# Rescheduling the last local-attention heads around the end of the second projection pass and the start of the output projection

A Trainium2 kernel in Tile, reviewed for correctness before it was run.

## The reference

~~~python
import jax, jax.numpy as jnp
from jax import lax
import numpy as np
D_MODEL = 2048
BATCH = 1
SEQ = 1024
DEPTH = 1
DEC_BATCH = 1
DEC_SEQ = 256
PAST_LEN = 128
HEAD_DIM = 128
N_HEADS_A = 8
N_KV_A = 2
N_HEADS_B = 8
D_A = N_HEADS_A * HEAD_DIM
D_KV_A = N_KV_A * HEAD_DIM
D_B = N_HEADS_B * HEAD_DIM
D_MIX = D_A + D_B
D_IN = D_A + 2 * D_KV_A + D_A + 4 * D_B
N_META = 16
GRID_W = 64
WIN_R_MAX = 8
WIN_C = 16
Q_BLOCK = 128
ROPE_THETA = 10000.0
EPS = 1e-6
kernel_name = "hymba_gqa_natten_encoder"
def rms_norm(x, w):
    xf = x.astype(jnp.float32)
    y = xf * lax.rsqrt(jnp.mean(xf * xf, axis=-1, keepdims=True) + EPS)
    return (y * w.astype(jnp.float32)).astype(x.dtype)
def split_points():
    sizes = [D_A, D_KV_A, D_KV_A, D_A, D_B, D_B, D_B, D_B]
    pts, acc = [], 0
    for s in sizes[:-1]:
        acc += s
        pts.append(acc)
    return pts
def axial_rope_tables(n_tok):
    t = jnp.arange(n_tok, dtype=jnp.int32)
    row = jnp.concatenate([jnp.full((N_META,), -1, jnp.int32), t // GRID_W]).astype(jnp.float32)
    col = jnp.concatenate([jnp.arange(N_META, dtype=jnp.int32), t % GRID_W]).astype(jnp.float32)
    half = HEAD_DIM // 2
    inv_freq = ROPE_THETA ** (-jnp.arange(0, half, 2, dtype=jnp.float32) / half)
    ang_r = row[:, None] * inv_freq[None, :]
    ang_c = col[:, None] * inv_freq[None, :]
    return (jnp.cos(ang_r), jnp.sin(ang_r), jnp.cos(ang_c), jnp.sin(ang_c))
def _rotate(x, cos, sin):
    x1, x2 = jnp.split(x, 2, axis=-1)
    c = cos[None, :, None, :]
    s = sin[None, :, None, :]
    return jnp.concatenate([x1 * c - x2 * s, x1 * s + x2 * c], axis=-1)
def apply_axial_rope(x, tabs):
    cr, sr, cc, sc = tabs
    xr, xc = jnp.split(x.astype(jnp.float32), 2, axis=-1)
    return jnp.concatenate([_rotate(xr, cr, sr), _rotate(xc, cc, sc)], axis=-1).astype(x.dtype)
def global_gqa(q, k, v):
    B, N = q.shape[0], q.shape[1]
    G = N_HEADS_A // N_KV_A
    scale = HEAD_DIM ** -0.5
    def attend(qb):
        L = qb.shape[1]
        qg = qb.reshape(B, L, N_KV_A, G, HEAD_DIM)
        s = jnp.einsum('blkgd,bskd->bkgls', qg, k).astype(jnp.float32) * scale
        p = jax.nn.softmax(s, axis=-1).astype(v.dtype)
        o = jnp.einsum('bkgls,bskd->blkgd', p, v)
        return o.reshape(B, L, D_A)
    o_meta = attend(q[:, :N_META])
    S = N - N_META
    nb = S // Q_BLOCK
    q_blocks = q[:, N_META:].reshape(B, nb, Q_BLOCK, N_HEADS_A, HEAD_DIM).transpose(1, 0, 2, 3, 4)
    o_real = lax.map(attend, q_blocks)
    o_real = o_real.transpose(1, 0, 2, 3).reshape(B, S, D_A)
    return jnp.concatenate([o_meta, o_real], axis=1)
def neighbourhood_tables(n_tok):
    rows = n_tok // GRID_W
    kr = min(WIN_R_MAX, rows)
    t = jnp.arange(n_tok, dtype=jnp.int32)
    r = t // GRID_W
    c = t % GRID_W
    r0 = jnp.clip(r - kr // 2, 0, rows - kr)
    c0 = jnp.clip(c - WIN_C // 2, 0, GRID_W - WIN_C)
    kr_idx = r0[:, None] + jnp.arange(kr, dtype=jnp.int32)[None, :]
    kc_idx = c0[:, None] + jnp.arange(WIN_C, dtype=jnp.int32)[None, :]
    key_idx = (kr_idx[:, :, None] * GRID_W + kc_idx[:, None, :]).reshape(n_tok, kr * WIN_C)
    off_r = kr_idx - r[:, None] + (WIN_R_MAX - 1)
    off_c = kc_idx - c[:, None] + (WIN_C - 1)
    bias_idx = (off_r[:, :, None] * (2 * WIN_C - 1) + off_c[:, None, :]).reshape(n_tok, kr * WIN_C)
    return key_idx, bias_idx
def neighbourhood_attention(q, k, v, rpb):
    B, N, H, Dh = q.shape
    S = N - N_META
    key_idx, bias_idx = neighbourhood_tables(S)
    W = key_idx.shape[1]
    rpb_flat = rpb.reshape(H, -1).astype(jnp.float32)
    scale = Dh ** -0.5
    qm, km, vm = q[:, :N_META], k[:, :N_META], v[:, :N_META]
    kx, vx = k[:, N_META:], v[:, N_META:]
    sm = jnp.einsum('bqhd,bkhd->bhqk', qm, km).astype(jnp.float32) * scale
    o_meta = jnp.einsum('bhqk,bkhd->bqhd', jax.nn.softmax(sm, axis=-1).astype(v.dtype), vm)
    def attend(args):
        qb, kidx, bidx = args
        kg = kx[:, kidx]
        vg = vx[:, kidx]
        s_win = jnp.einsum('bqhd,bqwhd->bhqw', qb, kg).astype(jnp.float32) * scale + rpb_flat[:, bidx][None]
        s_meta = jnp.einsum('bqhd,bkhd->bhqk', qb, km).astype(jnp.float32) * scale
        p = jax.nn.softmax(jnp.concatenate([s_meta, s_win], axis=-1), axis=-1).astype(v.dtype)
        return (jnp.einsum('bhqk,bkhd->bqhd', p[..., :N_META], vm)
                + jnp.einsum('bhqw,bqwhd->bqhd', p[..., N_META:], vg))
    nb = S // Q_BLOCK
    q_blocks = q[:, N_META:].reshape(B, nb, Q_BLOCK, H, Dh).transpose(1, 0, 2, 3, 4)
    o_real = lax.map(attend, (q_blocks, key_idx.reshape(nb, Q_BLOCK, W), bias_idx.reshape(nb, Q_BLOCK, W)))
    o_real = o_real.transpose(1, 0, 2, 3, 4).reshape(B, S, H * Dh)
    return jnp.concatenate([o_meta.reshape(B, N_META, H * Dh), o_real], axis=1)
def encoder_layer(h, norm_w, w_in, q_norm_a, k_norm_a, q_norm_b, k_norm_b, rpb, w_out, rope_tabs):
    B, N, _ = h.shape
    u = rms_norm(h, norm_w) @ w_in.astype(h.dtype)
    qa, ka, va, za, qb, kb, vb, zb = jnp.split(u, split_points(), axis=-1)
    qa = apply_axial_rope(rms_norm(qa.reshape(B, N, N_HEADS_A, HEAD_DIM), q_norm_a), rope_tabs)
    ka = apply_axial_rope(rms_norm(ka.reshape(B, N, N_KV_A, HEAD_DIM), k_norm_a), rope_tabs)
    va = va.reshape(B, N, N_KV_A, HEAD_DIM)
    ya = global_gqa(qa, ka, va) * jax.nn.silu(za)
    qb = rms_norm(qb.reshape(B, N, N_HEADS_B, HEAD_DIM), q_norm_b)
    kb = rms_norm(kb.reshape(B, N, N_HEADS_B, HEAD_DIM), k_norm_b)
    vb = vb.reshape(B, N, N_HEADS_B, HEAD_DIM)
    yb = neighbourhood_attention(qb, kb, vb, rpb) * jax.nn.silu(zb)
    y = jnp.concatenate([ya, yb], axis=-1) @ w_out.astype(h.dtype)
    return h + y
def setup_inputs(seed: int = 0) -> dict:
    key = jax.random.key(seed)
    ks = jax.random.split(key, 12)
    f32 = jnp.float32
    return {
        "x_prompt": jax.random.normal(ks[0], (BATCH, SEQ, D_MODEL), f32),
        "x_sample": jax.random.normal(ks[1], (DEC_BATCH, DEC_SEQ, D_MODEL), f32),
        "meta_tokens": jax.random.normal(ks[2], (N_META, D_MODEL), f32),
        "norm_w": 1.0 + 0.02 * jax.random.normal(ks[3], (DEPTH, D_MODEL), f32),
        "w_in": jax.random.normal(ks[4], (DEPTH, D_MODEL, D_IN), f32) * D_MODEL ** -0.5,
        "q_norm_a": 1.0 + 0.02 * jax.random.normal(ks[5], (DEPTH, HEAD_DIM), f32),
        "k_norm_a": 1.0 + 0.02 * jax.random.normal(ks[6], (DEPTH, HEAD_DIM), f32),
        "q_norm_b": 1.0 + 0.02 * jax.random.normal(ks[7], (DEPTH, HEAD_DIM), f32),
        "k_norm_b": 1.0 + 0.02 * jax.random.normal(ks[8], (DEPTH, HEAD_DIM), f32),
        "rpb": 0.1 * jax.random.normal(ks[9], (DEPTH, N_HEADS_B, 2 * WIN_R_MAX - 1, 2 * WIN_C - 1), f32),
        "w_out": jax.random.normal(ks[10], (DEPTH, D_MIX, D_MODEL), f32) * D_MIX ** -0.5,
    }
def reference(x_prompt, x_sample, meta_tokens, norm_w, w_in, q_norm_a, k_norm_a, q_norm_b, k_norm_b, rpb, w_out):
    def encode(x):
        B, S, _ = x.shape
        meta = jnp.broadcast_to(meta_tokens.astype(x.dtype)[None], (B, N_META, D_MODEL))
        h = jnp.concatenate([meta, x], axis=1)
        tabs = axial_rope_tables(S)
        for l in range(DEPTH):
            h = encoder_layer(h, norm_w[l], w_in[l], q_norm_a[l], k_norm_a[l],
                              q_norm_b[l], k_norm_b[l], rpb[l], w_out[l], tabs)
        return h[:, N_META:]
    y_prompt = encode(x_prompt)
    y_sample = encode(x_sample)
    return (y_prompt, y_sample)
_drawn_inputs = setup_inputs
def setup_inputs(seed=0):
    import zlib
    import numpy as np
    out = dict(_drawn_inputs(seed))
    spreads = {}
    factors = {'norm_w': 8.0,
     'q_norm_a': 8.0,
     'k_norm_a': 8.0,
     'q_norm_b': 8.0,
     'k_norm_b': 8.0,
     'rpb': 8.0}
    for name, (base, spread) in spreads.items():
        noise = np.random.default_rng([zlib.crc32(name.encode()), seed]).standard_normal(out[name].shape)
        drawn = base * np.exp(spread * noise) if base else spread * noise
        out[name] = __import__('jax').numpy.asarray(drawn.astype(out[name].dtype))
    for name, factor in factors.items():
        out[name] = (out[name] * factor).astype(out[name].dtype)
    return out
~~~

## The kernel before

This version passed the check below.

Parts that the change does not touch are left out, as marked.

~~~python
from contextlib import ExitStack
import numpy as np
import concourse.bacc as bacc
import concourse.bass as bass
import concourse.bass_isa as bass_isa
import concourse.tile as tile
from concourse import mybir
from concourse.bass_utils import run_bass_kernel_spmd
from concourse.masks import make_identity
F32 = mybir.dt.float32
F32R = mybir.dt.float32r
AF = mybir.ActivationFunctionType
ALU = mybir.AluOpType
RED = bass_isa.ReduceOp
PSUM = bass.MemoryType.PSUM
DRAM = bass.MemoryType.DRAM
P = 128
DM = 2048
KT = 16
NMETA = 16
M3 = 3 * NMETA
ML = 4 * NMETA
NS = 256
NP = 1024
# ... lines 25 to 27 left out
NB = 512
NT2 = 272
NX = 560
ALIGN = 128
NH = 8
EPS = 1e-6
SCALE = 128 ** -0.5
NEG = -1e30
QB = 256
WIN0 = (0, 1, 3, 4)
HALF = 192
WTYPE = (0, 1, 1, 2)
FILL = 1
WCH = 4
LAG = 6
TH = (NP + NS) // 2
NT = TH // P
FB = 512
FH = DM // 2
QA, KA, VA, ZA, QB_, KB, VB, ZB = 0, 8, 10, 12, 20, 28, 36, 44
AGAIN = {KA, VA, ZA} | {a + h for a in (QB_, KB, VB, ZB) for h in range(4, 8)}
class Kern:
    def __init__(self, tc, io):
        self.tc, self.nc, self.io = tc, tc.nc, io
    def split(self, hi, lo, full):
        nc = self.nc
        self.hi = nc.scalar.copy(hi, full).ins
        return nc.vector.tensor_tensor(out=lo, in0=full, in1=hi.bitcast(F32), op=ALU.subtract).ins
    def rsqrt(self, ms, n):
        nc = self.nc
        l = self.ev.tile([P, n], F32, tag="ev", name="rs_l")
        nc.scalar.activation(l[:], ms, AF.Ln)
        r0 = self.ev.tile([P, n], F32, tag="ev", name="rs_r0")
# ... lines 61 to 65 left out
    def start_chunk(self, T):
        self.xs, self.xraw = {}, {}
        self.scale = self.rb, self.eb = [self.one.tile([P, T], F32, tag=n, name=n) for n in ("rb", "eb")]
    def load_x(self, kt):
        if kt < KT and kt not in self.xraw:
            r = self.xr.tile([P, T1], F32, tag="xr", name="xr")
# ... lines 72 to 80 left out
    def get_x(self, kt):
        nc = self.nc
        if kt not in self.xs:
# ... lines 84 to 86 left out
            t = self.x.tile([P, 2, T1], F32R, tag="x", name="x", align_bytes=ALIGN)
# ... lines 88 to 102 left out
    def load_x2(self, kt):
# ... lines 104 to 106 left out
        for i in range(2):
            r = self.xr.tile([P, T1], F32, tag="xr", name="xq")
# ... lines 109 to 111 left out
    def square_x2(self, kt, rs):
        nc, n = self.nc, T2 // 2
        rb = self.scale2[0]
        for i, r in enumerate(rs):
            c = rb[:, n * i:n * i + n]
            with self.tc.issue_after(self.lasthi):
                nc.scalar.activation(c if kt == 0 else r, r, AF.Square, scale=DM ** -0.5)
            if kt:
                with self.tc.issue_after(self.lastsplit):
                    nc.vector.tensor_tensor(out=c, in0=c, in1=r, op=ALU.add)
        if kt == KT - 1:
            self.token_scale(*self.scale2, T2)
    def load_all_x(self):
        nc = self.nc
        for kt in range(KT):
            w = self.nw[:, kt:kt + 1]
            self.xs[kt] = []
            ta = self.x.tile([P, 2, NB], F32R, tag="xa", name="x", align_bytes=ALIGN)
            tb = self.xb.tile([P, NX], F32R, tag="xb", name="xb", align_bytes=ALIGN)
            o = 0
            for h, l in ((ta[:, 0], ta[:, 1]), (tb[:, :NT2], tb[:, NX - NT2:])):
                r, n = l.bitcast(F32), l.shape[1]
                with self.tc.issue_after(self.early):
                    nc.sync.dma_start(r, self.x2d[kt][:, o:o + n])
                nc.scalar.activation(h, r, AF.Copy, scale=w)
# ... lines 137 to 150 left out
    def strips(self, jobs, getx):
        nc, tc = self.nc, self.tc
        out = [[pool.tile([P, 512], F32, tag=tag, name="pp") for pool, tag in pools] for _, _, pools in jobs]
        for c in range(KT // WCH):
            ws = []
            for s, _, _ in jobs:
                with tc.high_priority(offset=self.woff):
                    w = self.raw.tile([P, WCH, P], F32, tag="raw", name="wr")
                    single = self.projected == 2 and c == 0 and not self.second
                    for i in range(0, WCH, 1 if single else WCH):
                        e = i + (1 if single else WCH)
                        self.lastw = nc.sync.dma_start(w[:, i:e], self.io["w_in"][s][:, c * WCH + i:c * WCH + e, :]).ins
                    wh = self.w.tile([P, WCH, P], F32R, tag="wh", name="wh")
                    wl = self.w.tile([P, WCH, P], F32R, tag="wl", name="wl")
                    if self.second and s not in AGAIN:
                        nc.sync.dma_start(wl[:].bitcast(F32), self.wld[s][:, c * WCH:(c + 1) * WCH, :])
                        nc.scalar.copy(wh[:], w[:])
                    else:
                        for i in range(0, WCH, 1 if single else WCH):
                            e = i + (1 if single else WCH)
                            self.lastsplit = self.split(wh[:, i:e], wl[:, i:e], w[:, i:e])
                            self.lasthi = self.hi
                ws.append((wh, wl))
                if not self.second and s not in AGAIN:
                    nc.sync.dma_start(self.wld[s][:, c * WCH:(c + 1) * WCH, :], wl[:].bitcast(F32))
            for b in range(len(jobs[0][1])):
                for k in range(WCH):
                    kt = c * WCH + k
                    xh, xl = getx(kt)[b]
                    first, last = kt == 0, kt == KT - 1
                    for (wh, wl), ps, (_, blocks, _) in zip(ws, out, jobs):
                        p, n = ps[b], blocks[b][1]
                        nc.tensor.matmul(p[:, :n], wh[:, k, :], xh[:, :n], start=first, stop=False)
                        nc.tensor.matmul(p[:, :n], wh[:, k, :], xl[:, :n], start=False, stop=False)
                        nc.tensor.matmul(p[:, :n], wl[:, k, :], xh[:, :n], start=False, stop=last)
        return out
    def qk_evac(self, ps, o, n, wc, rope, segs, full=None):
        nc = self.nc
        ms = self.ev.tile([P, n], F32, tag="ev", name="ms")
        nc.scalar.activation(ms[:], ps[:, :n], AF.Square, scale=P ** -0.5)
        m2 = self.ev.tile([P, n], F32, tag="ev", name="m2")
        nc.gpsimd.partition_all_reduce(m2[:], ms[:], P, RED.add)
        nc.vector.tensor_tensor(out=m2[:], in0=m2[:], in1=self.eb[:, o:o + n], op=ALU.add)
        if rope is not None:
            t = self.ev.tile([P, n], F32, tag="ev", name="t")
            nc.scalar.activation(t[:], ps[:, :n], AF.Copy, scale=wc)
            ts = self.ev.tile([P, n], F32, tag="ev", name="ts")
# ... lines 198 to 214 left out
    def v_rows(self, ps, o, n):
        vt = self.ev.tile([P, n], F32, tag="ev", name="vt")
        self.nc.vector.tensor_tensor(out=vt[:], in0=ps[:, :n], in1=self.rb[:, o:o + n], op=ALU.mult)
        return vt
    def v_turn(self, vt, offs, m=P):
        tp = self.tp.tile([P, 4, P], F32, tag="tp", name="tp")
        for i, o in enumerate(offs):
            self.nc.tensor.transpose(tp[:m, i, :], vt[:, o:o + m], self.ident[:])
        return tp[:m, :len(offs), :]
    def z_evac(self, ps, o, n, segs):
        nc = self.nc
        z = self.ev.tile([P, n], F32, tag="ev", name="z")
        nc.vector.tensor_tensor(out=z[:], in0=ps[:, :n], in1=self.rb[:, o:o + n], op=ALU.mult)
        a = self.ev.tile([P, n], F32, tag="ev", name="za")
# ... lines 229 to 235 left out
    def meta_scores(self, pm, meta, qh, ql, scale):
        nc = self.nc
        nc.tensor.matmul(pm[:ML + M3], meta, qh, start=True, stop=False)
        nc.tensor.matmul(pm[:ML + M3], meta, ql, start=False, stop=True)
        sm, sl = (self.sm.tile([M3, QB], F32, tag=n, name=n) for n in ("Sm", "Sl"))
        nc.scalar.activation(sl[:], pm[ML:ML + M3], AF.Copy, scale=scale)
        nc.vector.scalar_tensor_tensor(out=sm[:], in0=pm[:M3], scalar=scale, in1=sl[:], op0=ALU.mult, op1=ALU.add)
        return sm
    def all_max(self, m1, sm):
        nc = self.nc
        nc.vector.tensor_tensor(out=m1[:NMETA], in0=m1[:NMETA], in1=sm[:NMETA], op=ALU.max)
        ma = self.t.tile([P, QB], F32, tag="t", name="ma")
        nc.gpsimd.partition_all_reduce(ma[:], m1[:], P, RED.max)
        return ma
    def meta_probs(self, sm, ma, es):
# ... lines 251 to 258 left out
    def all_sum(self, a1, sm):
        nc = self.nc
        nc.vector.tensor_tensor(out=a1[:NMETA], in0=a1[:NMETA], in1=sm[:NMETA], op=ALU.add)
        tot = self.t.tile([P, QB], F32, tag="t", name="tot")
        nc.gpsimd.partition_all_reduce(tot[:], a1[:], P, RED.add)
        return tot
    def put_y(self, po, tot, zs, ydst):
        nc = self.nc
        r = self.t.tile([P, QB], F32, tag="t", name="r")
# ... lines 268 to 271 left out
        y = self.y.tile([P, QB], F32, tag="y", name="y")
# ... lines 273 to 279 left out
    def attend(self, q, zs, keys, meta, vals, vmeta, ydst):
# ... lines 281 to 283 left out
        S = []
        mx = None
        for p in range(nt // 2):
            ps = self.sp.tile([P, 2, QB], F32, tag="sp", name="sp")
            for i in range(2):
                kh, kl = keys[2 * p + i]
                nc.tensor.matmul(ps[:, i, :], kh, qh, start=True, stop=False)
                nc.tensor.matmul(ps[:, i, :], kh, ql, start=False, stop=False)
                nc.tensor.matmul(ps[:, i, :], kl, qh, start=False, stop=True)
            s = self.s.tile([P, 2, QB], F32, tag="S", name="S")
            nc.scalar.copy(s[:], ps[:])
            S.append(s)
            if p == 1:
                mx = self.mx.tile([P, 2, QB], F32, tag="mx", name="mx")
                nc.vector.tensor_tensor(out=mx[:], in0=S[0][:], in1=ps[:], op=ALU.max)
            elif p > 1:
                nc.vector.tensor_tensor(out=mx[:], in0=mx[:], in1=ps[:], op=ALU.max)
        pm = self.sp.tile([P, 2, QB], F32, tag="sp", name="sm_ps")
        sm = self.meta_scores(pm[:, 0, :], meta, qh, ql, 1.0)
        src = S[0] if mx is None else mx
        m1 = self.t.tile([P, QB], F32, tag="t", name="m1")
        nc.vector.tensor_tensor(out=m1[:], in0=src[:, 0, :], in1=src[:, 1, :], op=ALU.max)
        ma = self.all_max(m1, sm)
        mb = ma[:].unsqueeze(1).to_broadcast([P, 2, QB])
        for p in range(nt // 2):
# ... lines 309 to 311 left out
            if p == 1:
                acc = self.mx.tile([P, 2, QB], F32, tag="mx", name="acc")
# ... lines 314 to 318 left out
        a1 = self.t.tile([P, QB], F32, tag="t", name="a1")
        nc.vector.tensor_tensor(out=a1[:], in0=src[:, 0, :], in1=src[:, 1, :], op=ALU.add)
        tot = self.all_sum(a1, sm)
        po = self.op.tile([P, QB], F32, tag="po", name="po")
        for j in range(nt):
            p, i = divmod(j, 2)
            if i == 0:
                ph = self.ph.tile([P, 2, QB], F32R, tag="ph", name="ph", align_bytes=ALIGN)
                pl = self.ph.tile([P, 2, QB], F32R, tag="pl", name="pl", align_bytes=ALIGN)
                self.split(ph[:], pl[:], S[p][:])
            vh, vl = vals[j]
            nc.tensor.matmul(po[:], vh, ph[:, i, :], start=j == 0, stop=False)
            nc.tensor.matmul(po[:], vl, ph[:, i, :], start=False, stop=False)
            nc.tensor.matmul(po[:], vh, pl[:, i, :], start=False, stop=False)
        nc.tensor.matmul(po[:], vmeta, pm3[:], start=False, stop=True)
        self.put_y(po, tot, zs, ydst)
    def attend_sample(self, q, zs, k, km, vals, vmeta, tab, ydst):
        nc = self.nc
        ps = self.sp.tile([P, 2, QB], F32, tag="sp", name="sp")
        ps = ps[:].rearrange("p a b -> p (a b)")
        for i in range(2):
            nc.tensor.matmul(ps[:, HALF * i:HALF * i + HALF], k[:, P * i:P * i + P], q[:, 64 * i:64 * i + HALF], start=True, stop=True)
        pm = self.sp.tile([P, 2, QB], F32, tag="sp", name="sm_ps")
        nc.tensor.matmul(pm[:M3, 0, :], km, q, start=True, stop=True)
        sm = self.sm.tile([M3, QB], F32, tag="Sm", name="Sm")
        nc.scalar.activation(sm[:], pm[:M3, 0, :], AF.Copy, scale=SCALE)
        s = self.s.tile([P, 2, QB], F32, tag="S", name="S")
# ... lines 346 to 348 left out
        def ap(t, off, dims):
            return bass.AP(t.tensor, t.offset + off, [list(t.ap[0])] + dims)
        def gather(name, op):
            m = self.t.tile([P, QB], F32, tag="t", name=name)
            nc.vector.tensor_copy(ap(m[:], 0, [[192, 2], [1, 64]]), ap(s, 0, [[320, 2], [1, 64]]))
            nc.vector.tensor_tensor(out=m[:, 64:192], in0=s[:, 64:192], in1=s[:, 192:320], op=op)
            return m
        ma = self.all_max(gather("m1", ALU.max), sm)
        v = ap(s, 0, [[HALF, 2], [1, HALF]])
        nc.vector.tensor_tensor(out=v, in0=v, in1=ap(ma[:], 0, [[64, 2], [1, HALF]]), op=ALU.subtract)
# ... lines 359 to 361 left out
        po = self.op.tile([P, QB], F32, tag="po", name="po")
        nc.tensor.matmul(po[:], vmeta, pm3[:], start=True, stop=False)
        for i in range(2):
            nc.tensor.matmul(po[:, 64 * i:64 * i + HALF], vals[:, i, :], s[:, HALF * i:HALF * i + HALF], start=False, stop=i == 1)
        self.put_y(po, tot, zs, ydst)
    def attend_strip(self, q, qf, zs, k, meta, vals, vmeta, tab, w, ydst):
# ... lines 368 to 371 left out
        pa = self.sp.tile([P, 2, QB], F32, tag="sp", name="sp")
        pb = self.sp.tile([P, 2, QB], F32, tag="sp", name="sp")
        sa = self.s.tile([P, 2, QB], F32, tag="S", name="S")
        sb = self.s.tile([P, 2, QB], F32, tag="S", name="S")
# ... lines 376 to 378 left out
        for t in (0, 3, 1, 2):
            a, e = groups[t]
            dst = part(pa, pb, t)
            o = 256 * t + 32 * WIN0[w]
            nc.tensor.matmul(dst, k[:, o:o + P], qfv[:, a:e, :], start=True, stop=True)
            if t == 3:
                sm = self.meta_scores(pa[:, 256:], meta, qv[:, 0], qv[:, 1], SCALE)
# ... lines 386 to 389 left out
        def ap(t, off, dims):
            return bass.AP(t.tensor, t.offset + off, [list(t.ap[0])] + dims)
        def gather(name, op):
            m = self.t.tile([P, QB], F32, tag="t", name=name)
# ... lines 394 to 397 left out
            return m
        ma = self.all_max(gather("m1", ALU.max), sm)
        nc.vector.tensor_tensor(out=sa[:, :256], in0=sa[:, :256], in1=ma[:], op=ALU.subtract)
        nc.scalar.activation(sa[:, :256], sa[:, :256], AF.Exp)
# ... lines 402 to 406 left out
        po = self.op.tile([P, QB], F32, tag="po", name="po")
        nc.tensor.matmul(po[:], vmeta, pm3[:], start=True, stop=False)
        for t in (0, 3, 1, 2):
            a, e = groups[t]
            nc.tensor.matmul(po[:, 64 * a:64 * e], vals[:, t, :], part(sa, sb, t), start=False, stop=t == 2)
        self.put_y(po, tot, zs, ydst)
    def bias_table(self, h, name, shape):
        tab = self.tab.tile([P, *shape], F32, tag="bt", name=name)
        with self.tc.issue_after(self.lastw):
            self.nc.sync.dma_start(tab[:], self.io[name][h])
        return tab
    def rows_out(self, vt, n, dst, o):
        nc = self.nc
        for a in range(0, n, 4 * P):
            offs = range(a, min(n, a + 4 * P), P)
            full = [x for x in offs if x + P <= n]
            t = self.ev.tile([P, 4, P], F32, tag="ev", name="vl")
            tp = self.tp.tile([P, 4, P], F32, tag="tp", name="tp")
            for i, x in enumerate(offs):
                m = min(P, n - x)
                nc.tensor.transpose(tp[:m, i, :], vt[:, x:x + m], self.ident[:])
            f = len(full)
            nc.scalar.copy(t[:, :f, :], tp[:, :f, :])
            nc.sync.dma_start(dst[o + a:o + a + P * f].rearrange("(t p) d -> p t d", p=P), t[:, :f, :])
            if f < len(offs):
                m = n - offs[f]
                t = self.ev.tile([m, P], F32, tag="ev", name="vl")
                nc.scalar.copy(t[:], tp[:m, f, :])
                nc.sync.dma_start(dst[o + n - m:o + n], t[:])
    def copy_km(self, k):
        km = self.k.tile([P, 8, NMETA], F32R, tag="km", name="km")[:, :7]
# ... lines 438 to 443 left out
    def meta_tiles(self):
        self.npm = 0
        self.pms = [self.mt.tile([P, QB], F32R, tag=f"Pm{i}", name="Pm") for i in range(2)]
        self.vm3 = self.mt.tile([P, P], F32R, tag="vm", name="vm3")
        for t in (*self.pms, self.vm3):
            self.nc.gpsimd.memset(t[:].bitcast(F32), 0.0)
    def project(self, *parts):
        if not self.second:
            self.projected += len(parts)
            if self.projected > 18:
                next(self.sums, None)
            kt = self.projected - 33
            for i in [i for i in self.xsq if i < kt]:
                self.square_x2(i, self.xsq.pop(i))
            if 0 <= kt < KT:
                with self.tc.issue_after(self.lastw):
                    self.xsq[kt] = self.load_x2(kt)
            if self.projected == 48:
# ... lines 462 to 465 left out
    def w_sums(self):
# ... lines 467 to 469 left out
        for k in range(8):
            for o in range(0, FH, FB):
                q = {}
                for n, j, c in (("12", k, FH + o), ("11", k, o), ("22", 8 + k, FH + o), ("21", 8 + k, o)):
                    r = self.xr.tile([P, FB], F32, tag="xr", name="wq")
                    nc.sync.dma_start(r[:], w[:, j, c:c + FB])
                    q[n] = r[:]
                yield
                with self.tc.issue_after(self.lastsplit):
                    sub(q["11"], q["12"], q["11"])
                    sub(q["12"], q["22"], q["12"])
                    sub(q["22"], q["22"], q["11"])
                    sub(q["21"], q["22"], q["21"])
                for n, p in (("11", 5), ("12", 7), ("22", 6), ("21", 4)):
                    nc.sync.dma_start(self.td[p][:, k, o:o + FB], q[n])
                yield
    def chunk1(self):
        nc, io = self.nc, self.io
        self.woff, self.second, self.projected, self.sums = 0, False, 0, self.w_sums()
        self.scale2 = [self.one2.tile([P, T2], F32, tag=n, name=n) for n in ("rb2", "eb2")]
        self.xsq = {}
# ... lines 491 to 493 left out
        rope = self.tab.tile([P, 2, T1], F32, tag="bt", name="rope")
        ct, st = rope[:, 0, :], rope[:, 1, :]
        B0, BQ = (0, T1), (0, NS + C1P)
        PM = NS + C1P
        def kb_strip(s, g, wc):
            kf = self.k.tile([P, T1], F32, tag="k1", name="kcf")
            def evac(ps):
                self.qk_evac(ps[0], 0, T1, wc, None, [], kf[:])
                nc.sync.dma_start(self.kfd[g][:], kf[:, NS:])
                km = self.k.tile([P, 8, NMETA], F32, tag="km", name="kmf")[:, :3]
# ... lines 504 to 506 left out
        def qb_strip(s, h, wc):
            q = self.s.tile([P, 2, QB], F32, tag="S", name="qs")
# ... lines 509 to 515 left out
        def k_strip(s, g, wc, rope):
            kt_ = self.k.tile([P, 2, T1], F32R, tag="k1", name="kc1")
# ... lines 518 to 522 left out
        def v_strip(s, g):
            loc = g > 1
            vs = self.v.tile([P, 2 if loc else 4, P], F32 if loc else F32R, tag="v0", name="vs")
            vm = self.v.tile([NMETA, 2, P], F32R, tag="vm1", name="vm")
# ... lines 527 to 538 left out
        def q_strip(s, h, wc, rope):
            q = self.s.tile([P, 2, QB], F32R, tag="S", name="qs")
            def evac(ps):
                o, n = BQ
                qp = [self.ev.tile([P, C1P], F32R, tag="ev", name="qp") for _ in range(2)]
# ... lines 544 to 549 left out
        def z_strip(s, h):
            z = self.mx.tile([P, QB], F32, tag="mx", name="zs")
            def evac(ps):
                zp = self.ev.tile([P, C1P], F32, tag="ev", name="zp")
# ... lines 554 to 590 left out
    def chunk2(self):
# ... lines 592 to 595 left out
        rope = self.tab.tile([P, 2, T2], F32, tag="bt", name="rope2")
# ... lines 597 to 599 left out
        BL = [(0, NB), (NB, T2 - NB)]
        def k_first(g):
            t = self.k.tile([P, 2 * NP + 2 * NMETA], F32R, tag="k1", name="kf", align_bytes=ALIGN)
# ... lines 603 to 619 left out
        def v_tiles(g):
            h, l = (self.v.tile([P, 8, P], F32R, tag=f"v{i}", name="va", align_bytes=ALIGN) for i in range(2))
# ... lines 622 to 625 left out
        def v_windows(h):
            v = []
            for i in range(2):
                t = self.v.tile([P, 8, P], F32, tag=f"v{i}", name="vw", align_bytes=ALIGN)
# ... lines 630 to 634 left out
        def q_strip(s, h, wc, rope):
            q = self.q.tile([P, 2, NP], F32R, tag="q", name="q", align_bytes=ALIGN)
# ... lines 637 to 643 left out
        def z_strip(s, h):
            z = self.z.tile([P, NP], F32, tag="z", name="z")
# ... lines 646 to 656 left out
        def z_late(s, dst):
            def evac(ps):
                for p, (o, n) in zip(ps, BL):
                    zt = self.ev.tile([P, n], F32, tag="ev", name="zt")
# ... lines 661 to 663 left out
        def k_load(g):
            k = self.k.tile([P, NP + NMETA], F32, tag="k1", name="kfull", align_bytes=ALIGN)
# ... lines 666 to 668 left out
            km = self.k.tile([P, 8, NMETA], F32R, tag="km", name="km")[:, :7]
# ... lines 670 to 673 left out
        def q_load(h):
            qf = self.qf.tile([P, NP], F32, tag="qf", name="qfull")
            nc.sync.dma_start(qf[:, :C1P], self.qfd[h][:])
            nc.sync.dma_start(qf[:, C1P:], self.q2d[h][:])
            q = self.q.tile([P, 2, NP], F32R, tag="q", name="q", align_bytes=ALIGN)
            self.split(q[:, 0, :], q[:, 1, :], qf[:])
            return q, qf
        def z_load(h):
            z = self.z.tile([P, NP], F32, tag="z", name="z")
            nc.sync.dma_start(z[:], self.zd[h][:])
            return z
        def strips_of(t):
            return t.rearrange("p (g r) -> p g r", g=4)
        def run_block(h, b, q, z, k, v, tab):
            k, km = k
            v, vm = v
            if tab is not None:
                c = slice(64 * b, 64 * b + 64)
                q, qf = q
                self.attend_strip(q, qf, strips_of(z[:])[:, :, c], k, km, v[b], vm[:], tab, b,
                                  self.yd[1][:, b // 2:NP // P:2, h - 8, 64 * (b % 2):64 * (b % 2) + 64])
                return
            c = slice(QB * b, QB * b + QB)
            keys = [(k[:, 0, o:o + P], k[:, 1, o:o + P]) for o in range(0, NP, P)]
            self.attend(q[:, :, c], z[:, c], keys, km, v, vm[:], self.yd[0][:, 2 * b:2 * b + 2, h, :])
        def run(h, q, z, k, v, tab):
            for b in range(4):
                run_block(h, b, q, z, k, v, tab)
        def local_blocks():
            def load(h):
                k, v = k_load(2 + h), v_windows(h)
                tab, q, z = self.bias_table(h, "bt", (3, 384)), q_load(8 + h), z_load(8 + h)
                return q, z, k, v, tab
            tiles = load(0)
            for h in range(NH):
                for b in range(4):
                    run_block(8 + h, b, *tiles)
                    if b == 3 and h + 1 < NH:
                        tiles = load(h + 1)
                    yield
        pr = self.project
        kw, qw, kwb, qwb = (self.nqkw[:, i:i + 1] for i in (1, 0, 3, 2))
        late = []
        for h in range(NH):
            late += [v_rows_of(VB + h, 2 + h), qk_late(KB + h, kwb, self.k2d[2 + h]), qk_late(QB_ + h, qwb, self.q2d[8 + h]),
                     z_late(ZB + h, self.zd[8 + h])]
        def fill(n):
            for _ in range(min(n, len(late))):
                pr(late.pop(0))
        for g in range(2):
            if g == 0:
                k, _ = pr(k_strip(KA, 0, kw, True), v_rows_of(VA, 0))
            else:
                k, = pr(k_strip(KA + g, g, kw, True))
                pr(v_rows_of(VA + g, g))
            v = v_tiles(g)
            for h in range(4 * g, 4 * g + 4):
                z, = pr(z_strip(ZA + h, h) + (((self.sp, "sp"),) if h == 0 else ()))
                q, = pr(q_strip(QA + h, h, qw, True))
                run(h, q, z, k, v, None)
                fill(FILL)
        self.blocks = local_blocks()
        n, done = len(late), 0
        for i in range(n):
            fill(1)
            while done < 4 * (NH - 1) and done * n < 4 * (NH - 1) * (i + 1):
                next(self.blocks)
                done += 1
    def in_order(self, traced):
        cur = self.nc.cur_bb.bb.instructions
        last = {}
        for n, i in enumerate(cur):
            if n >= traced and i.engine in last:
                self.tc.add_manual_dep(i, last[i.engine], mybir.DependencyInfo(
                    mybir.DependencyClass.NoSync, mybir.DependencyReason.DATA), reason="in_order")
            last[i.engine] = i.name
        return len(cur)
    def y_load(self, p, t):
        def half(i, h):
            r = self.yr.tile([P, 8, P], F32, tag="yr", name="yr")
            self.nc.sync.dma_start(r[:], self.yd[i][:, NT * h + t])
            return r[:]
        if p in (1, 2):
            los = [self.w.tile([P, WCH, P], F32R, tag="wl", name="yl") for _ in range(2)]
            for i, l in enumerate(los):
                self.lasty = self.nc.sync.dma_start(l[:].bitcast(F32), self.yd[p - 1][:, t, WCH * i:WCH * i + WCH]).ins
            return los
        return [half(*x) for x in {7: [(0, 0), (0, 1)], 5: [(0, 1), (1, 1)], 6: [(0, 0)], 3: [(1, 0)], 4: [(1, 1)]}[p]]
    def y_operand(self, p, t, r):
        nc = self.nc
        if p in (1, 2):
            his, los, full = [], r, [l[:].bitcast(F32) for l in r]
            for l, f in zip(los, full):
                his.append(self.w.tile([P, WCH, P], F32R, tag="wh", name="yh"))
                self.split(his[-1][:], l[:], f)
            return his, los
# ... lines 770 to 779 left out
        for i in range(2):
            his.append(self.w.tile([P, WCH, P], F32R, tag="wh", name="yh"))
            los.append(self.w.tile([P, WCH, P], F32R, tag="wl", name="yl"))
            self.split(his[i][:], los[i][:], v[:, WCH * i:WCH * i + WCH])
        return his, los
    def w_load(self, p, j):
        b, k = divmod(j, 8)
        src = {1: (0, 0), 2: (8, 0), 3: (8, FH)}.get(p)
        r = self.xb.tile([P, FB], F32, tag="xb", name="ww", align_bytes=ALIGN)[:]
        if src is None:
            self.nc.sync.dma_start(r, self.td[p][:, k, FB * b:FB * b + FB])
        else:
            self.nc.sync.dma_start(r, self.io["w_out"][:, src[0] + k, src[1] + FB * b:][:, :FB])
        return r
    def w_operand(self, r):
        w = self.x.tile([P, 2, FB], F32R, tag="xa", name="wm", align_bytes=ALIGN)
        self.split(w[:, 0, :], w[:, 1, :], r)
        return w
    def x_load(self, p, t, b):
        if p not in (2, 7, 3, 4):
            return None
        o = self.ob.tile([P, FB], F32, tag="o", name="o")
        c, h = {2: (0, 0), 7: (1, 1), 3: (1, 0), 4: (0, 1)}[p]
        self.nc.sync.dma_start(o[:], self.io["xr"][:, NT * h + t, FH * c + FB * b:][:, :FB])
        return o
    def products(self, ws, y):
        nc = self.nc
        ps = self.pq.tile([P, FB], F32, tag="pq", name="pq")
        for k in range(8):
            wh, wl = ws[k][:, 0, :], ws[k][:, 1, :]
            yh, yl = (a[k // WCH][:, k % WCH, :] for a in y)
            nc.tensor.matmul(ps[:], yh, wh, start=k == 0, stop=False)
            nc.tensor.matmul(ps[:], yh, wl, start=False, stop=False)
            nc.tensor.matmul(ps[:], yl, wh, start=False, stop=k == 7)
        return ps[:]
    def out_sums(self, p, i, ps, o):
        nc = self.nc
        def add(out, a, b, op=ALU.add):
            nc.vector.tensor_tensor(out=out, in0=a, in1=b, op=op)
        if p == 1:
            self.U[i] = (self.us if i < 8 else self.raw).tile([P, FB], F32, tag="u" if i < 8 else "raw", name="u")
            nc.scalar.copy(self.U[i][:], ps)
            return None
        if p == 5:
            self.V[i] = self.vs.tile([P, FB], F32, tag="v", name="v")
            nc.scalar.copy(self.V[i][:], ps)
            return None
        u = self.U[i][:]
        if p == 6:
            add(u, ps, u)
            add(self.V[i][:], self.V[i][:], u)
            return None
        if p in (2, 4):
            add(o[:], o[:], u)
            add(o[:], o[:], ps, ALU.add if p == 2 else ALU.subtract)
            return o
        add(o[:], o[:], self.V[i][:])
        add(o[:], ps, o[:])
        if p == 7:
            add(u, ps, u)
        return o
    def store(self, o, p, t, b):
        c, h = {2: (0, 0), 7: (1, 1), 3: (1, 0), 4: (0, 1)}[p]
        self.nc.sync.dma_start(self.io["y"][:, NT * h + t, FH * c + FB * b:][:, :FB], o[:])
    def outproj(self, end_attention):
        self.U, self.V = {}, {}
        order = (1, 2, 5, 6, 7, 3, 4)
        N = 2 * NT * len(order)
        def step(n):
            q, r = divmod(n, 2 * NT)
            return order[q], *divmod(r, 2)
        def tile_of(m):
            return order[m // NT], m % NT
        M = NT * len(order)
        yr, ys, wr, ws, x, out = {}, {}, {}, {}, {}, {}
        def load_y(m):
            if m < M and m not in yr:
                yr[m] = self.y_load(*tile_of(m))
        def make_y(m):
# ... lines 859 to 876 left out
        for n in range(N):
            p, t, b = step(n)
            q, m = n // (2 * NT), n // 2
            if n == 2 * NT - 1:
                for _ in self.blocks:
                    pass
            if n == 2 * NT:
                end_attention()
                traced = len(self.nc.cur_bb.bb.instructions)
            if n - 2 in out:
                self.store(out.pop(n - 2), *step(n - 2))
            last = t == NT - 1
            if NT - 3 <= t < NT - 1:
                with self.tc.issue_after(self.lasty):
                    for j in range(4):
                        load_w(q + 1, 8 * (t - NT + 3) + 4 * b + j)
            if q:
                for i in (n, n + 1, n + 2):
                    if i < N and i not in x:
                        x[i] = self.x_load(*step(i))
            direct = m + 1 < 2 * NT
            if direct:
                (load_y, make_y)[b](m + 1)
            elif m + 2 < M:
                load_y(m + 2)
            if b == 0 and not direct:
                make_y(m + 1)
            ps = self.products([ws[q, 8 * b + k] for k in range(8)], ys[m])
            if last:
                for k in range(8):
                    make_w(q + 1, 8 * b + k)
            o = self.out_sums(p, 2 * t + b, ps, x.pop(n, None))
            if o:
                out[n] = o
            if 2 < n < 2 * NT:
                next(self.blocks, None)
            if traced:
                traced = self.in_order(traced)
        for n in sorted(out):
            self.store(out[n], *step(n))
    def build(self):
        tc, nc, io = self.tc, self.nc, self.io
        self.woff = 300
        nc.scalar.preload_act_table_set("natural_log_exp_and_others")
        with tc.tile_pool(name="dr", bufs=1, space=DRAM) as dp, tc.tile_pool(name="const", bufs=1) as cp, \
                tc.tile_pool(name="raw", bufs=3) as self.raw, tc.tile_pool(name="w", bufs=4) as self.w:
            self.kd = [dp.tile([P, 2, NMETA + C1P], F32, name=f"kd{g}") for g in range(2)]
            self.kfd = [dp.tile([P, NMETA + C1P], F32, name=f"kfd{g}") for g in range(10)]
            self.vn = [dp.tile([NP, P], F32, name=f"vn{g}") for g in range(10)]
            self.vmd = [dp.tile([M3, P], F32, name=f"vmd{g}") for g in range(10)]
            self.qd = [dp.tile([P, 2, C1P], F32, name=f"qd{h}") for h in range(8)]
            self.qfd = [dp.tile([P, C1P], F32, name=f"qfd{h}") for h in range(16)]
            self.zd = [dp.tile([P, NP], F32, name=f"zd{h}") for h in range(16)]
            self.k2d = [dp.tile([P, T2], F32, name=f"k2d{g}") for g in range(10)]
            self.q2d = [dp.tile([P, T2], F32, name=f"q2d{h}") for h in range(16)]
            self.yd = [dp.tile([P, 2 * NT, 8, P], F32, name=f"yd{i}") for i in range(2)]
            self.x2d = [dp.tile([P, T2], F32, name=f"x2d{k}") for k in range(KT)]
            self.wld = [dp.tile([P, KT, P], F32, name=f"wld{c}") for c in range(52)]
            self.td = {p: dp.tile([P, 8, FH], F32, name=f"td{p}") for p in (5, 6, 7, 4)}
            self.ident = cp.tile([P, P], F32, name="ident")
            make_identity(nc, self.ident)
            self.nw = cp.tile([P, KT], F32, name="nw")
            self.nqkw = cp.tile([P, 4], F32, name="nqkw")
            self.qkw = cp.tile([P, 4], F32, name="qkw")
            with ExitStack() as ps, ExitStack() as es_y:
                def pool(stack, name, bufs, **kw):
                    setattr(self, name, stack.enter_context(tc.tile_pool(name=name, bufs=bufs, **kw)))
# ... lines 944 to 948 left out
                self.pad.tile([P, 24], F32, name="pad")
# ... lines 950 to 954 left out
                raw = self.raw
                with ExitStack() as es_1:
                    pool(es_1, "x", 16, side="right")
                    for name, bufs in (("raw", 5), ("tab", 1), ("k", 1), ("v", 1), *work, ("y", 2), ("one", 1), ("ev", 9), ("xr", 10)):
# ... lines 959 to 971 left out
                def end_attention():
                    es_attn.close()
                    for name, bufs in (("yr", 4), ("ysp", 1), ("vs", 2 * NT), ("ob", 5)):
                        pool(es_y, name, bufs, **kw)
                    self.ysum = [self.ysp.tile([P, 8, P], F32, tag=f"ys{k}", name="ysum") for k in range(NT)]
# ... lines 977 to 995 left out
def _bias(rpb):
# ... lines 997 to 1003 left out
    dr, dc = np.clip(kr - qr + 7, 0, 14), np.clip(kc - qc + 15, 0, 30)
    return np.where(ok, rpb[:, dr, dc], np.float32(NEG)).reshape(NH, P, 3, 384)
def _bias_sample(rpb):
    i, a, b = np.meshgrid(np.arange(4), np.arange(4), np.arange(8), indexing="ij")
# ... lines 1008 to 1012 left out
    dr, dc = kr - qr + 7, np.clip(kc - qc + 15, 0, 30)
    return np.where(ok, rpb[:, dr, dc], np.float32(NEG)).reshape(NH, P, 2 * HALF)
def _lay(x):
    return np.ascontiguousarray(x.reshape(x.shape[0], KT, P).transpose(2, 1, 0))
# ... lines 1017 to 1021 left out
def kernel(x_prompt, x_sample, meta_tokens, norm_w, w_in, q_norm_a, k_norm_a, q_norm_b, k_norm_b, rpb, w_out):
# ... lines 1023 to 1027 left out
    x = np.concatenate([a["x_sample"][0][gs], xp[:C1P], a["meta"], xp[C1P:]])
    ins = {
        "x1": _lay(x[:T1]), "x2": _lay(x[T1:]),
        "norm_w": np.ascontiguousarray(a["norm_w"][0].reshape(KT, P).T),
# ... lines 1032 to 1035 left out
    }
    outs = {"y": (P, 2 * NT, DM)}
    nc = bacc.Bacc("TRN2", target_bir_lowering=False, num_devices=1, dynamic_dma_scratch_size=4096)
    io = {k: nc.dram_tensor(f"in_{k}", v.shape, mybir.dt.from_np(v.dtype), kind="ExternalInput").ap() for k, v in ins.items()}
    io.update({k: nc.dram_tensor(f"out_{k}", s, F32, kind="ExternalOutput").ap() for k, s in outs.items()})
    with tile.TileContext(nc, schedule_with_timeline_sim=True) as tc:
        Kern(tc, io).build()
    r = run_bass_kernel_spmd(nc, [{f"in_{k}": v for k, v in ins.items()}], core_ids=[0])
    y = r.results[0]["out_y"].transpose(1, 0, 2).reshape(NP + NS, DM)
    outs = np.empty((1, NP, DM), np.float32), np.empty((1, NS, DM), np.float32)
# ... lines 1046 to 1048 left out
~~~

## The change

The change gets the last neighbourhood-attention heads out of the way sooner. The blocks of head 6 are pulled forward over the last few projection strips. The load of head 7 becomes a generator step of its own, taken once every projection has been traced. The four blocks of head 7 are then interleaved with the output projection from its first step, with their PE work queued behind that step's last matmul so that the projection keeps its place.

~~~diff
--- before.py
+++ after.py
@@ -707,10 +707,13 @@
             tiles = load(0)
             for h in range(NH):
                 for b in range(4):
                     run_block(8 + h, b, *tiles)
-                    if b == 3 and h + 1 < NH:
+                    if b == 3 and h + 2 < NH:
                         tiles = load(h + 1)
+                    yield
+                if h + 2 == NH:
+                    tiles = load(h + 1)
                     yield
         pr = self.project
         kw, qw, kwb, qwb = (self.nqkw[:, i:i + 1] for i in (1, 0, 3, 2))
         late = []
@@ -735,11 +738,12 @@
         self.blocks = local_blocks()
         n, done = len(late), 0
         for i in range(n):
             fill(1)
-            while done < 4 * (NH - 1) and done * n < 4 * (NH - 1) * (i + 1):
+            while done < 4 * (NH - 1) and done * n < 4 * (NH - 1) * (i + 1 + max(0, i + 5 - n) / 3):
                 next(self.blocks)
                 done += 1
+        next(self.blocks)
     def in_order(self, traced):
         cur = self.nc.cur_bb.bb.instructions
         last = {}
         for n, i in enumerate(cur):
@@ -809,9 +813,9 @@
             wh, wl = ws[k][:, 0, :], ws[k][:, 1, :]
             yh, yl = (a[k // WCH][:, k % WCH, :] for a in y)
             nc.tensor.matmul(ps[:], yh, wh, start=k == 0, stop=False)
             nc.tensor.matmul(ps[:], yh, wl, start=False, stop=False)
-            nc.tensor.matmul(ps[:], yl, wh, start=False, stop=k == 7)
+            self.lastmm = nc.tensor.matmul(ps[:], yl, wh, start=False, stop=k == 7).ins
         return ps[:]
     def out_sums(self, p, i, ps, o):
         nc = self.nc
         def add(out, a, b, op=ALU.add):
@@ -907,10 +911,11 @@
                     make_w(q + 1, 8 * b + k)
             o = self.out_sums(p, 2 * t + b, ps, x.pop(n, None))
             if o:
                 out[n] = o
-            if 2 < n < 2 * NT:
-                next(self.blocks, None)
+            if n < 2 * NT:
+                with self.tc.issue_after(self.lastmm):
+                    next(self.blocks, None)
             if traced:
                 traced = self.in_order(traced)
         for n in sorted(out):
             self.store(out[n], *step(n))
~~~

## The check

The check is the build for the chip, then a run in the instruction-level simulator with its race detector on. The run must end, and the outputs must be finite and agree with the reference within bounds. The ways it can end:

A. it passes
B. a data race: two accesses to the same memory (SBUF, PSUM or DRAM) that nothing orders, a PSUM bank conflict among them
C. a semaphore race: a wait that different increments can meet, or an increment or clear that is not ordered with a wait and can change what the wait sees
D. deadlock or hang: instructions wait on each other for ever, whether the build finds the cycle, the simulator stops, or the run times out
E. NaN or inf turns up in an output or on the way
F. wrong values: finite, but they differ from the reference by more than the check allows
G. a read of memory that was never written or still holds another tile's data, or an access out of bounds
H. the build refuses the kernel: no space, an operand or instruction that the hardware rules do not allow, or a check of the builder such as low-precision accumulation
I. the chip stops the program with an error

## The review, before the run

The highest risk is trace order against DRAM scratch. `load(h)` reads `k2d`, `q2d`, `zd` and `vn`, which the `late` strips write. Tile orders a read only behind writes traced before it, so an early load would read unwritten DRAM.

**Count of strips.** `late` has 8 × 4 = 32 entries. The two `g` loops call `fill(FILL)` eight times, so `n` = 24. After `fill(1)` at trip `i`, 9 + i entries are done. Head h is therefore complete from i = 4h − 5.

**Pacing.** The extra term `max(0, i + 5 - n) / 3` is zero through i = 19.
- `load(h)` for h = 1..6 happens inside the 4h-th `next`. These land at i = 2, 6, 9, 12, 16 and 19.
- The requirements are −1, 3, 7, 11, 15 and 19, so all hold. Head 6 is exact: 28·20/24 = 23.3, so `done` becomes 24 at i = 19, where 28 entries are finished.
- From there `done` is 25 at i = 20, 27 at i = 21 and 28 at i = 22, where 28·24/24 = 28. Those steps are the blocks of head 6, already loaded.

**Head 7.** Its last strip is traced at i = 23. Under the old generator the 28th step would have loaded it at i = 22, one strip early. The new guard `if b == 3 and h + 2 < NH` suppresses that load. `if h + 2 == NH` places it after the fourth yield of h = 6. The cap `done < 4 * (NH - 1)` stops the loop at 28, and the trailing `next(self.blocks)` is exactly the 29th step. `load(7)` therefore follows every write it reads.

**Generator length.** There are 32 block yields plus one load yield. Chunk 2 consumes 29, leaving four blocks. 2·NT = 10, so outproj calls `next` at n = 0..9. Blocks 0..3 run at n = 0..3. The call at n = 4 ends the generator, and later calls return the default. The drain at n = 9 finds nothing left.

**`yd[1]` writer and reader.** Pass 1 reads only `yd[0]`. The first read of `yd[1]` is `load_y(5)` at n = 8, b = 0. Head 7's last `put_y` is traced at n = 3, earlier than before, so the store-to-load dependency exists.

**`lastmm`.** `products` runs before the new `with` in the same trip, so the attribute is set at n = 0. The edge goes from later PE instructions to an earlier one, so alone it cannot make a cycle.

**Slots.** A deadlock would need `products(n)` to wait on a tile that head 7 holds. It uses `pq`, `wh`, `wl`, `xa` and `xb`; the visible attention path uses `sp`, `po`, `S`, `t`, `Sm`, `Sl`, `y` and head tiles. `wl` needs two tiles per y tile with two y tiles in flight, which fits `bufs=4`. `U[8]` and `U[9]` use `raw`, which attention does not use. Head 7's loads come after every reader of head 6's tiles, so `k1`, `q`, `qf`, `z`, `bt` and `v0`/`v1` can recycle.

**Pool lifetimes.** All loads still happen inside `chunk2`. Attention blocks already ran inside outproj in the passing version. `end_attention` at n = 10 still follows the last block. No pool size or tag changes, so space is unchanged.

**`bias_table`.** It uses `issue_after(self.lastw)`. For head 7, `lastw` is still from the final strip. This call is not nested inside the new `issue_after`, because that load runs in chunk 2.

**`in_order`.** It starts at n = 10, after the generator is exhausted, so its chains are as before.

**PSUM and semaphores.** No bank, start/stop flag or explicit semaphore changes. Tile creates the waits and bank ordering.

**Numerics.** The arithmetic and operands are identical. The sample path is untouched.

The place that deserves the least trust is the exact-fit load of head 6 at i = 19, with the shift of head 7's load behind the last strip. Both work out by count. The remaining doubt is slot behaviour under the new PE edges, since some pool sizes are not shown.

A 93%, B 1%, C 0.5%, D 3%, E 0.3%, F 0.7%, G 1%, H 0.4%, I 0.1%.

Forecast: A.

## The result

The version passed the check. It also gave the right result on a Trainium2 chip.

## An earlier try

An earlier version of this change produced NaN or inf:

~~~text
NonfiniteError: zd15_138 has 100352 nan elements, 76.5625%
~~~

From that version to this one:

~~~diff
--- before.py
+++ after.py
@@ -702,20 +702,23 @@
         def local_blocks():
             def load(h):
                 k, v = k_load(2 + h), v_windows(h)
                 tab, q, z = self.bias_table(h, "bt", (3, 384)), q_load(8 + h), z_load(8 + h)
                 return q, z, k, v, tab
             tiles = load(0)
             for h in range(NH):
                 for b in range(4):
                     run_block(8 + h, b, *tiles)
-                    if b == 3 and h + 1 < NH:
+                    if b == 3 and h + 2 < NH:
                         tiles = load(h + 1)
+                    yield
+                if h + 2 == NH:
+                    tiles = load(h + 1)
                     yield
         pr = self.project
         kw, qw, kwb, qwb = (self.nqkw[:, i:i + 1] for i in (1, 0, 3, 2))
         late = []
         for h in range(NH):
             late += [v_rows_of(VB + h, 2 + h), qk_late(KB + h, kwb, self.k2d[2 + h]), qk_late(QB_ + h, qwb, self.q2d[8 + h]),
                      z_late(ZB + h, self.zd[8 + h])]
         def fill(n):
             for _ in range(min(n, len(late))):
@@ -733,18 +736,19 @@
                 run(h, q, z, k, v, None)
                 fill(FILL)
         self.blocks = local_blocks()
         n, done = len(late), 0
         for i in range(n):
             fill(1)
             while done < 4 * (NH - 1) and done * n < 4 * (NH - 1) * (i + 1 + max(0, i + 5 - n) / 3):
                 next(self.blocks)
                 done += 1
+        next(self.blocks)
     def in_order(self, traced):
         cur = self.nc.cur_bb.bb.instructions
         last = {}
         for n, i in enumerate(cur):
             if n >= traced and i.engine in last:
                 self.tc.add_manual_dep(i, last[i.engine], mybir.DependencyInfo(
                     mybir.DependencyClass.NoSync, mybir.DependencyReason.DATA), reason="in_order")
             last[i.engine] = i.name
         return len(cur)
~~~

## Which parts matter

Each of these was run through the same check:

- the change without its part at lines 711 to 713 (from `if b == 3 and h + 1 < NH:`) of the kernel before: produced NaN or inf ("NonfiniteError: zd15_138 has 100352 nan elements, 76.5625%")
- the change without its part at lines 739 to 742 (from `while done < 4 * (NH - 1) and done * n < 4 * (NH - 1) * (i + 1):`) of the kernel before: passed the check

## Why

The riskiest accesses are the loads of the last two heads. `load(h)` reads `k2d`, `q2d`, `zd` and `vn`, which the `late` strips write to DRAM. On its own, Tile orders a load behind a write only if the write was traced first. A load traced before the write gets no wait on it, and the simulator fills unwritten memory with NaN.

**Head 7.** `late` has 32 entries. The two `g` loops call `fill(FILL)` eight times, so `n` is 24, and after `fill(1)` in trip i, 9 + i entries are traced. The new term `max(0, i + 5 - n) / 3` equals 1 at i = 22, so the limit is 28·24/24 = 28 and `done` reaches 28 there. Only 31 entries are traced by then, and the missing one is `z_late(ZB + h, self.zd[8 + h])` for h = 7, the second-pass writer of `zd[15]`.

The old guard `if b == 3 and h + 1 < NH:` puts `load(7)` inside the 28th step. With the old pacing that step falls at i = 23, behind all 32 entries. With the new pacing it falls at i = 22, one strip early.

The new guard `h + 2 < NH` keeps the load out of the 28th step, and `if h + 2 == NH:` makes it the 29th. The loop cannot take a 29th step, because `done` stops at 28. The trailing `next(self.blocks)` takes it after the last `fill(1)`.

**What the runs decide.** The earlier try had the new pacing with the old generator and failed with `zd15_138 has 100352 nan elements, 76.5625%`. A `zd` tile has 128 × 1024 = 131072 elements, and 100352 is 128 × 784, with 784 = `NB` + `NT2`. That fits a tile holding its 240 columns from the first pass and none from the second. Leaving out only the generator part gave the same error, although the trailing `next` was present. The guard and the separate load step are thus what the new pacing needs.

Leaving out the pacing part passed. The chunk-2 loop then takes 28 steps, and `load(7)` is the first step inside the output projection, still behind every strip. The pacing and the trailing `next` are therefore not needed for correctness.

**Head 6.** Its load is in the 24th step, which falls at i = 19: 28·20/24 = 23.3. At that trip exactly 28 entries are traced, and head 6 needs 28. The extra term is still zero there. If it began four trips sooner (`i + 9 - n`), it would be 1 at i = 18, the limit would be 28·20/24 = 23.3, and the load would come with 27 entries traced. That slip was not run.

**Output projection.** The generator has 33 yields and chunk 2 takes 29. The four blocks of head 7 run at n = 0 to 3. The first `load_y` of `yd[1]` is `load_y(5)` at n = 8, behind the last block, and the drain at n = 9 precedes `end_attention()` at n = 10. `self.lastmm` is set by `products` before the `with` in the same trip, so its edge points back to a matmul already traced.

**Not settled.** The `lastmm` edge and the wider range `n < 2 * NT` were never left out alone, so no run shows whether either is needed. Whether the new order is faster is not shown.

## On a chip

The version gave the right result on a Trainium2 chip, which closes the question of values for that run, but neither the pass nor that run shows whether the new order saves time. The loads that read scratch written by earlier DMAs need a wait on the writer's completion semaphore, because two DMAs on one engine or queue are not ordered; this rests on the Trainium skill page "DMA: Bandwidth & Descriptors". Nothing shown says what a read of never-written scratch would return on the chip, so the NaN that exposed the earlier try need not appear there.

## The review in hindsight

The forecast was right. The deciding step was the count of strips against generator steps: "Under the old generator the 28th step would have loaded it at i = 22, one strip early." The earlier try and the run without the generator part both failed in exactly that place, on `zd15`. The review then closed the suspicion with the guard, the cap of 28 and the trailing `next`, each quoted as a line.

It also worked out that head 6's load fits exactly at i = 19, and it named these two loads as deserving the least trust.

The chances put D above E and G together, although an early DRAM load would show as NaN or an unwritten read. The review had settled the loads by count and named slot behaviour as the remaining doubt, since some pool sizes are not shown; it had found no concrete waiter and holder for a deadlock.

## What to carry to other kernels

When a change alters the pace of a generator whose steps also load scratch, count for each load how many writers have been traced at that step. Do this at the trip in which each load falls under the new pace; here the fault was at i = 22, which is neither the trip where the pacing term first becomes nonzero nor the last trip. On its own, Tile orders a load behind writes already traced, so a load traced ahead of one of its writers reads memory which that writer has not filled, and here it showed as NaN in the scratch tile whose last writer was traced last. If a step mixes compute with the next load, giving the load its own step lets the compute move forward without it.
